# A change to a kernel

A Trainium2 kernel in raw Bass. Each change is traced through the code before it is run; then its result is given, and at the end why.

## The inputs

From the reference program:

~~~python
D_MODEL = 1024
BATCH = 1
SEQ = 512
DEPTH = 2
DEC_BATCH = 1
DEC_SEQ = 32
PAST_LEN = 256
CHUNK = 64
PLE_DIM = 256
EPS = 1e-6
GM_CHUNK = 128
GM_GROUPS = 8
GM_DIM = D_MODEL
GM_GDIM = GM_DIM // GM_GROUPS
SSM_HEADS = 16
SSM_HEAD_DIM = 64
SSM_DIM = SSM_HEADS * SSM_HEAD_DIM
SSM_GROUPS = 2
SSM_STATE = 128
SSM_CONV = 4
SSM_CONV_DIM = SSM_DIM + 2 * SSM_GROUPS * SSM_STATE
RET_HEADS = 8
RET_DK = 128
RET_DV = 256
RET_QK = RET_HEADS * RET_DK
RET_V = RET_HEADS * RET_DV
ROPE_BASE = 10000.0
D_FF = 2816
FFN_CONV = 3
IN0 = 2 * GM_DIM + SSM_DIM + SSM_CONV_DIM + SSM_HEADS
MIX0 = GM_DIM + SSM_DIM
IN1 = 2 * RET_QK + 2 * RET_V
SPLIT0 = (GM_DIM, 2 * GM_DIM, 2 * GM_DIM + SSM_DIM, 2 * GM_DIM + SSM_DIM + SSM_CONV_DIM)
SPLIT1 = (RET_QK, 2 * RET_QK, 2 * RET_QK + RET_V)
kernel_name = 'chunk_causal_gmlp_ssd_retention_convffn_step'
~~~

The reference program's inputs, by name, type and shape:

~~~text
x_prompt: float32 [1, 512, 1024]
x_sample: float32 [1, 32, 1024]
state_ssm_conv: float32 [1, 3, 1536]
state_ssm: float32 [1, 16, 64, 128]
state_ret: float32 [1, 8, 128, 256]
state_ffn_conv: float32 [2, 1, 2, 2816]
p_prompt: float32 [2, 1, 512, 256]
p_sample: float32 [2, 1, 32, 256]
norm_mix: float32 [2, 1024]
norm_ffn: float32 [2, 1024]
norm_ple: float32 [2, 1024]
norm_final: float32 [1024]
l0_w_in: float32 [1024, 4624]
gm_v_gain: float32 [1024]
gm_w_s: float32 [8, 128, 128]
gm_b_s: float32 [8, 128]
ssm_conv_w: float32 [4, 1536]
ssm_conv_b: float32 [1536]
ssm_dt_bias: float32 [16]
ssm_a_log: float32 [16]
ssm_d: float32 [16]
ssm_norm: float32 [1024]
l0_w_out: float32 [2048, 1024]
l1_w_in: float32 [1024, 6144]
ret_norm: float32 [2048]
l1_w_out: float32 [2048, 1024]
ffn_w_gate: float32 [2, 1024, 2816]
ffn_w_up: float32 [2, 1024, 2816]
ffn_conv_w: float32 [2, 3, 2816]
ffn_conv_b: float32 [2, 2816]
ffn_w_down: float32 [2, 2816, 1024]
ple_w_gate: float32 [2, 1024, 1024]
ple_w_proj: float32 [2, 256, 1024]
~~~

## The kernel

This version passes the check below. Parts that the changes do not touch are left out, as marked.

~~~python
import numpy as np
P = 128
TP, TS = 512, 32
T = TP + TS
HALF = 256
D = 1024
KD = D // P
D_FF = 2816
FT = D_FF // P
FFN_PARTS = (8, 8, 6)
GROUPS = 8
SH, SP_, SN = 16, 64, 128
XBC = (SH * SP_ + 2 * 2 * SN) // P
RH, RDK, RDV = 8, 128, 256
PAST = 256
CH = 128
NC = TP // CH
EPS = 1e-6
RING = 4
# ... lines 20 to 30 left out
    for layer in range(2):
        if layer:
            t += [("heads_a", 30, 8, 1), ("ret_a", 8, 8, 1), ("heads_b", 18, 8, 1), ("ret_b", 8, 8, 1)]
        for part, n in enumerate(FFN_PARTS):
# ... lines 35 to 39 left out
        self.name, self.slabs, self.kt, self.m, self.s0, self.g0 = name, slabs, kt, m, slab0, group0
# ... lines 41 to 49 left out
class At:
    def __init__(self, c, k=0, i=None):
        self.c, self.k, self.i = c, k, i
    def __add__(self, n):
        return At(self.c + n, self.k, self.i)
    def __mul__(self, n):
        return At(self.c * n, self.k * n, self.i)
    def div(self, n):
        assert self.k % n == 0
        return At(self.c // n, self.k // n, self.i)
    def mod(self, n):
        assert self.k % n == 0
        return self.c % n
    @property
    def v(self):
        return self.c if self.i is None or not self.k else self.i * self.k + self.c
def each(eng, count, body, per=4, peel=0, least=3):
    for n in range(peel):
        body(At(n))
    turns = (count - peel) // per
    if turns >= least:
        with eng.Fori(0, turns) as i:
            for j in range(per):
                body(At(peel + j, per, i))
    else:
        turns = 0
    for n in range(peel + turns * per, count):
        body(At(n))
def build(nc, A, O):
# ... lines 79 to 81 left out
    F = mybir.dt.float32
    R = mybir.dt.float32r
# ... lines 84 to 87 left out
    PH, NSLABS = phases()
# ... lines 89 to 99 left out
    with ctx:
        def sb(name, cols, dt=F):
            return ctx.enter_context(nc.sbuf_tensor(name, [P, cols], dt))
        sems = {}
        def sem(name):
            if name not in sems:
                sems[name] = ctx.enter_context(nc.semaphore(name))
            return sems[name]
        x = sb("x", KD * T)
        op_hi, op_lo = [sb("op0_hi", KD * T, R)], [sb("op0_lo", KD * T, R)]
        early = nc.sbuf_base
        op_hi.append(sb("op1_hi", KD * T, R))
        op_lo.append(sb("op1_lo", KD * T, R))
        ARENA = 15200
        arena = sb("arena", ARENA)
        ssq = sb("ssq", T)
        u_g = nc.alloc_sbuf_tensor_at("u_g", [P, KD * T], F, offset=early)
        v_tok = nc.alloc_sbuf_tensor_at("v_tok", [P, GROUPS * VT], F, offset=early + 4 * KD * T)
        SLAB = 8 * P
        w_raw = sb("w_raw", RING * SLAB)
        w_hi = sb("w_hi", RING * SLAB, R)
        w_lo = sb("w_lo", RING * SLAB, R)
        vec = sb("vec", NVEC)
        rstd = sb("rstd", T)
        ident = sb("ident", P)
        ones = sb("ones", P)
# ... lines 126 to 132 stand in the diff
        head_rows = sb("head_rows", 3 * SH)
        a_row = sb("a_row", SH)
        conv_state = sb("conv_state", XBC * 3)
        conv_tail = sb("conv_tail", XBC * 6)
        w_dt = sb("w_dt", 8 * SH)
# ... lines 138 to 143 stand in the diff
            def take(self, n):
                v = arena[:, self.at:self.at + n]
                self.at += n
                assert self.at <= ARENA, self.at
                return v
        V_OVER = GROUPS * VT - KD * T
        bc_tok = arena[:, 0:512]
        NP_ = (NC + 1) * SH
# ... lines 152 to 155 left out
        gain_rows = r.take(D)
        p_a, p_b, p_c = (r.take(NP_) for _ in range(3))
# ... lines 158 to 162 left out
        w_spatial, bs_pad = r.take(D), r.take(D)
        dt_t = r.take(T)
        r = Region(temps)
        x_tok, xs, xsd, y_tok, mix = (r.take(n) for n in (D, D, D, D, 2 * 512))
# ... lines 167 to 177 left out
        p_proj = r.take(KD * T)
        p_raw = p_proj[:, 0:2 * T]
        gate_t = r.take(2 * T)
# ... lines 181 to 195 left out
        proj = ctx.enter_context(nc.psum_tensor("proj", [P, 4, 512], F))
        Q = ctx.enter_context(nc.psum_tensor("Q", [P, 4, 512], F))
        w_loaded = [sem(f"w_loaded{i}") for i in range(RING)]
        w_hi_done, w_lo_done = sem("w_hi_done"), sem("w_lo_done")
        tile_done = sem("tile_done")
        tile_read = sem("tile_read")
        consts_in = sem("consts_in")
        stored = sem("stored")
        def part(buf, n, lo, size, pitch=T):
            if isinstance(n, int):
                return buf[:, n * pitch + lo:n * pitch + lo + size]
            return buf[:, ds((n * pitch + lo).v, size)]
        def col(table, n):
            return vec[:, ds((n + VEC[table]).v, 1)] if not isinstance(n, int) else vec[:, VEC[table] + n:VEC[table] + n + 1]
# ... lines 210 to 213 left out
        def out_prompt(g, rows=P):
            q = g.mod(2)
            return proj[0:rows, 2 * q:2 * q + 2, 0:HALF]
        def out_sample(g, rows=P):
# ... lines 218 to 220 left out
        def nsem(kind):
            return sem("norm_" + kind)
        def ncount(name, kind, n):
            before = NORMS.index(name) * RISES[kind]
            return (n + before).v if isinstance(n, At) else n + before
        def slab(pe, ph, n, ops, ready=None, k0=0, ks=None):
            s = n + ph.s0
            slot = s.mod(RING)
            ks = range(ph.kt) if ks is None else ks
            if 0 in ks:
                pe.wait_ge(w_lo_done, (s + 1).v)
            for m in range(ph.m):
                g = (n * ph.m) + (ph.g0 + m)
                if 0 in ks and (g.k or g.c >= 2):
                    pe.wait_ge(tile_read, (g + -1).v)
                for k in ks:
                    if ready:
                        pe.wait_ge(ready[0], ready[1] + k)
                    lo = slot * SLAB + (k * ph.m + m) * P
                    passes = ((w_hi, op_hi[ops]), (w_hi, op_lo[ops]), (w_lo, op_hi[ops]))
                    for j, (w, o) in enumerate(passes):
                        for half in range(2):
                            size = HALF if half == 0 else HALF + TS
                            at = (k0 + k) * T + half * HALF
                            last = nc.tensor.matmul(proj[:, 2 * g.mod(2) + half, 0:size], w[:, lo:lo + P],
                                                    o[:, at:at + size], start=(k == 0 and j == 0),
                                                    stop=(k == ph.kt - 1 and j == 2))
                if ph.kt - 1 in ks:
                    last.then_inc(tile_done, 1)
        def mean_square(pe, name, free=()):
            pe.wait_ge(nsem("ssq"), ncount(name, "ssq", KD))
            for s_, v_ in free:
                pe.wait_ge(s_, v_)
            nc.tensor.matmul(Q[:, 2, 0:HALF], ones[:, :], ssq[:, 0:HALF], start=True, stop=True)
            nc.tensor.matmul(Q[:, 3, 0:HALF + TS], ones[:, :], ssq[:, HALF:T], start=True, stop=True)\
                .then_inc(nsem("ms"), 1)
        def split_high(act, s):
            width = phase_of(s.c).width
            slot = s.mod(RING)
            act.wait_ge(w_loaded[slot], (s.div(RING) * 16 + 16).v)
            c = slot * SLAB
            nc.scalar.activation(w_hi[:, c:c + width], w_raw[:, c:c + width], ACT.Copy).then_inc(w_hi_done, 1)
        def split_ahead(act, ph, n):
            s = n + ph.s0
            if not n.k and s.c + RING >= NSLABS:
                return
            g = (n * ph.m) + (ph.g0 + ph.m)
            act.wait_ge(tile_done, g.v)
            split_high(act, s + RING)
        def each_ahead(act, ph, body, per=4, peel=0):
            nxt = phase_of(ph.s0 + ph.slabs)
# ... lines 272 to 277 left out
        def act_root(act, name):
            act.wait_ge(nsem("ms"), ncount(name, "ms", 1))
            nc.scalar.activation(rstd_root[:, 0:HALF], Q[:, 2, 0:HALF], ACT.Sqrt, bias=eps[:, 0:1], scale=1.0 / D)
            nc.scalar.activation(rstd_root[:, HALF:T], Q[:, 3, 0:HALF + TS], ACT.Sqrt, bias=eps[:, 0:1],
                                 scale=1.0 / D).then_inc(nsem("root"), 1)
        def dve_rstd(dve, name):
            dve.wait_ge(nsem("root"), ncount(name, "root", 1))
            nc.vector.reciprocal(rstd[:, :], rstd_root[:, :]).then_inc(nsem("rstd"), 1)
            dve.wait_ge(nsem("rstd"), ncount(name, "rstd", 1))
        def act_operand(act, name, n, src):
            gain, ops = NORM[name]
            nc.scalar.activation(part(op_hi[ops], n, 0, T), src, ACT.Copy, scale=col(gain, n))\
                .then_inc(nsem("hi"), 1)
            act_square(act, name, n, src)
        def act_square(act, name, n, src):
            q = n.mod(2)
            if n.k or n.c >= 2:
                act.wait_ge(nsem("ssq"), ncount(name, "ssq", n + -1))
            nc.scalar.activation(sq[:, q * T:(q + 1) * T], src, ACT.Square).then_inc(nsem("sq"), 1)
        def dve_operand(dve, name, n, src):
            gain, ops = NORM[name]
            dve.wait_ge(nsem("hi"), ncount(name, "hi", n + 1))
            nc.vector.scalar_tensor_tensor(out=part(op_lo[ops], n, 0, T), in0=src, scalar=col(gain, n),
                                           in1=part(op_hi[ops], n, 0, T), op0=ALU.mult, op1=ALU.subtract)\
                .then_inc(nsem("lo"), 1)
        def pool_squares(pool, name, before):
            if before:
                pool.wait_ge(nsem("ms"), ncount(before, "ms", 1))
            nc.gpsimd.memset(ssq[:, :], 0.0).then_inc(nsem("zero"), 1)
            pool.wait_ge(nsem("zero"), ncount(name, "zero", 1))
        def pool_square(pool, name, n):
            q = n.mod(2)
            pool.wait_ge(nsem("sq"), ncount(name, "sq", n + 1))
            if n.k or n.c >= 1:
                pool.wait_ge(nsem("ssq"), ncount(name, "ssq", n))
            nc.gpsimd.tensor_tensor(ssq[:, :], ssq[:, :], sq[:, q * T:(q + 1) * T], ALU.add)\
                .then_inc(nsem("ssq"), 1)
        def split_low(pool, s):
            width = phase_of(s.c).width
            c = s.mod(RING) * SLAB
            pool.wait_ge(w_hi_done, (s + 1).v)
            nc.gpsimd.tensor_tensor(w_lo[:, c:c + width], w_raw[:, c:c + width], w_hi[:, c:c + width],
                                    ALU.subtract).then_inc(w_lo_done, 1)
        def low_ahead(pool, ph, n):
            s = n + (ph.s0 + RING)
            if n.k or s.c < NSLABS:
                split_low(pool, s)
        block = ctx.enter_context(nc.Block())
# ... lines 326 to 331 stand in the diff
        SSD_PIECES = ((1, 1, 5, 2, 2),) * NC + ((1, 1, 5, 2, 3),)
        SSD_MIXED = ((), (2,), (3,), (5,), (6,))
        SSD_END = ((1,), (), (4,), (), (7,))
        LAYER = ("n_ffn0", "n_ffn1")
        PLE = ("n_ple0", "n_ple1")
        N_CONSTS = 7
        def heads(eng, head, between, drain=None):
            head("heads_a", At(0), 0)
# ... lines 340 to 348 left out
        def _(sp):
            def load(dst, src):
                sp.dma_start(dst, src).then_inc(consts_in, 16)
            def weights(name, done=0):
                ph = PH[name]
                def one(n):
                    s = n + ph.s0
                    slot = s.mod(RING)
                    if s.k or s.c >= RING:
                        sp.wait_ge(w_lo_done, (s + (1 - RING)).v)
                    src = A["w_" + ph.name][ds(n.v, 1), :, :] if n.k else A["w_" + ph.name][n.c:n.c + 1, :, :]
                    sp.dma_start(w_raw[:, slot * SLAB:slot * SLAB + ph.width],
                                 src.rearrange("a p w -> (a p) w")).then_inc(w_loaded[slot], 16)
# ... lines 362 to 366 left out
            def store(dst, src):
                sp.dma_start(dst, src).then_inc(stored, 16)
# ... lines 369 to 372 left out
            sp.dma_start(vec[:, :], A["vec"]).then_inc(sem("vec_in"), 16)
            for k in range(1, KD, 2):
                sp.dma_start(x[:, k * T:(k + 1) * T], A["x"][:, k * T:(k + 1) * T]).then_inc(sem(f"x_in{k}"), 16)
# ... lines 376 to 380 left out
            sp.dma_start(gain_rows, A["gain_rows"]).then_inc(sem("gain_in"), 16)
# ... lines 382 to 384 left out
            for dst, name in ((w_spatial, "w_spatial"), (bs_pad, "bs_pad")):
                sp.dma_start(dst, A[name]).then_inc(sem("gm_in"), 16)
            sp.dma_start(s_sample, A["ssm_state"]).then_inc(sem("s_in_loaded"), 16)
            weights("v", RING)
# ... lines 389 to 391 left out
            sp.wait_ge(sem("conv_tailed"), XBC)
            store(O["conv_tail"], conv_tail[:, :])
            sp.wait_ge(sem("s_new"), 4 * (NC + 1))
            store(O["ssm_prompt"], s_prompt)
            store(O["ssm_sample"], s_sample)
            for name in ("down00", "gu01"):
                weights(name)
            for layer in range(2):
# ... lines 400 to 403 left out
                    weights("ret_b")
                    weights("gu10")
                    weights("down10")
                    weights("gu11")
                weights(f"down{layer}1")
                weights(f"gu{layer}2")
                weights(f"down{layer}2")
                weights(f"pp{layer}")
# ... lines 412 to 419 stand in the diff
        @block.gpsimd
        def _(pool):
            sub, mul = ALU.subtract, ALU.mult
            def phase(name, job=None, per=4):
                def one(n):
                    low_ahead(pool, PH[name], n)
                    if job:
                        job(n)
                each_ahead(pool, PH[name], one, per)
            pool_squares(pool, "n_in", None)
            for n in range(RING):
# ... lines 431 to 433 left out
            phase("v")
            phase("u")
            phase("xbc")
            low_ahead(pool, PH["outa"], At(0))
# ... lines 438 to 460 left out
            for layer in range(2):
                if layer:
# ... lines 463 to 470 left out
                    heads(pool, head, lambda: phase("ret_a"))
                    pool_squares(pool, "n_ffn1", "n_mix1")
                    phase("ret_b", lambda n: pool_square(pool, "n_ffn1", n))
                off = 0
                for part_, nt in enumerate(FFN_PARTS):
                    gu = PH[f"gu{layer}{part_}"]
                    def gated(n, off=off, gu=gu):
# ... lines 478 to 482 left out
                        pool.wait_ge(tile_read, (n + (gu.g0 - 2)).v)
                        nc.gpsimd.tensor_tensor(fsgr[:, q * T:(q + 1) * T], fsg[:, q * T:(q + 1) * T], rstd[:, :],
                                                mul).then_inc(sem("f_scaled"), 1)
                    phase(f"gu{layer}{part_}", gated)
                    if part_ == 2:
                        pool_squares(pool, PLE[layer], LAYER[layer])
                        phase(f"down{layer}2", lambda n: pool_square(pool, PLE[layer], n))
                    else:
                        phase(f"down{layer}{part_}")
                    off += nt
# ... lines 493 to 499 stand in the diff
                ins = nc.scalar.activation(dst, src, f, **kw)
                if signal:
                    ins.then_inc(sem(signal), 1)
                return ins
            def phase(name, job=None, per=4, peel=0):
                def one(n):
                    split_ahead(act, PH[name], n)
                    if job:
                        job(n)
                each_ahead(act, PH[name], one, per, peel)
            def updated(name, g0):
                def job(n):
                    act.wait_ge(tile_read, (n + (g0 + 1)).v)
# ... lines 513 to 519 left out
            for k in range(KD):
                act.wait_ge(sem(f"x_in{k}"), 16)
                run(part(op_hi[0], k, 0, T), part(x, k, 0, T), ACT.Copy, scale=col("mix0", k)).then_inc(nsem("hi"), 1)
# ... lines 523 to 539 left out
            for n in range(KD):
# ... lines 541 to 543 left out
                else:
                    act.wait_ge(tile_read, PH["v"].g0 + n + 1)
# ... lines 546 to 552 left out
            for n in range(KD):
# ... lines 554 to 556 left out
                act.wait_ge(tile_read, PH["u"].g0 + n + 1)
# ... lines 558 to 579 left out
            def conv_first(n):
# ... lines 581 to 583 left out
                act.wait_ge(tile_read, PH["xbc"].g0 + n + 1)
                run(conv[:, q * (T + 3):(q + 1) * (T + 3)], xpad[:, at:at + T + 3], ACT.Identity, "x_tap",
                    bias=col("ssm_b", n), scale=col("ssm_w", n))
# ... lines 587 to 605 left out
            def chunk(p, rows):
# ... lines 607 to 628 left out
                for half in range(2):
                    act.wait_ge(sem("y_turned"), 2 * p + half + 1)
                    dst = xbc[:, 4 * half * T:4 * (half + 1) * T].rearrange("p (f t) -> p f t", f=4)
                    src = four(Q[:, half, :])
# ... lines 633 to 651 left out
            for layer in range(2):
                if layer:
# ... lines 654 to 664 left out
                    def turn4(h):
                        act.wait_ge(sem("r_state"), (h * 5 + 5).v)
                        for name, src in (("ret_prompt", s_hist[:, (NC - 1) * RDV:]), ("ret_sample", s_out)):
                            dst = O[name][ds(h.v, 1), :, :].rearrange("a p e -> (a p) e") if h.k else O[name][h.c, :, :]
                            act.dma_start(dst, src).then_inc(sem("ret_stored"), 16)
# ... lines 670 to 677 left out
                    def head(name, h, h0):
                        n = (h + -h0) * 6
                        g0 = n + PH[name].g0
# ... lines 681 to 683 left out
                        last = not h.k and h.c == RH - 1
                        for r_ in range(6):
# ... lines 686 to 698 left out
                            act_wait = (g0 + (r_ + 1)).v
                            if r_ < 2:
                                act.wait_ge(tile_read, act_wait)
# ... lines 702 to 705 left out
                            elif r_ >= 4:
                                act.wait_ge(tile_read, act_wait)
                                gt = g_s[:, (r_ - 4) * T:(r_ - 3) * T]
# ... lines 709 to 713 left out
                    heads(act, head, lambda: phase("ret_a"), drain)
# ... lines 715 to 717 left out
                for part_, nt in enumerate(FFN_PARTS):
                    gu = PH[f"gu{layer}{part_}"]
                    def gate_up(n, off=off, gu=gu):
# ... lines 721 to 734 left out
                        else:
                            act.wait_ge(tile_read, (n + (gu.g0 + 1)).v)
# ... lines 737 to 739 left out
                    if layer == 0 and part_ == 0:
                        act.wait_ge(stored, 16 * 3)
# ... lines 742 to 747 left out
                    if part_ == 2:
                        act.wait_ge(sem(f"p_in{layer}"), 16)
                        run(op_hi[HID[layer]][:, 6 * T:8 * T], p_raw, ACT.Copy, "p_hi")
                        down = PH[f"down{layer}2"]
                        phase(down.name, updated(PLE[layer], down.g0))
                    else:
                        phase(f"down{layer}{part_}")
                    off += nt
                phase(f"pp{layer}")
                act_root(act, PLE[layer])
                nxt = ("n_mix1", "n_out")[layer]
                def gate_job(n):
                    q = n.mod(2)
                    act.wait_ge(tile_read, (n + (PH[f"gate{layer}"].g0 + 1)).v)
                    gt = gate_t[:, q * T:(q + 1) * T]
                    run(gt, gt, ACT.Sigmoid, "g_sig")
                    act.wait_ge(sem("gate_added"), (n + (1 + layer * KD)).v)
                    if layer == 0:
# ... lines 766 to 773 stand in the diff
            def mm(out, w, o, start=True, stop=True):
                return nc.tensor.matmul(out, w, o, start=start, stop=stop)
            def phase(name, ops, ready=None, per=4, hook=None, k0=0, start=0):
                ph = PH[name]
                def one(n):
                    slab(pe, ph, n, ops, ready, k0)
                    if hook and not n.k and n.c == 0:
                        hook()
                each(pe, ph.slabs, one, per, peel=4 if hook else 0, least=2)
            def norm(name):
                def hook():
                    mean_square(pe, name)
                return hook
            def v_turn(g):
# ... lines 788 to 792 left out
                if g == 1:
                    pe.wait_ge(nsem("root"), ncount("n_in", "root", 1))
# ... lines 795 to 797 left out
                nc.tensor.transpose(Q[0:TS, 2 * q + 1, 0:P], v[:, TP:T], ident[:, :]).then_inc(sem("v_turned"), 1)
            def first_slab():
                def one_pass(w, o, j, signal):
                    for k in range(KD):
                        if signal:
                            pe.wait_ge(signal, k + 1)
                        for half in range(2):
                            size = HALF if half == 0 else HALF + TS
                            at = k * T + half * HALF
                            last = mm(proj[:, half, 0:size], w[:, k * P:(k + 1) * P], o[:, at:at + size],
# ... lines 808 to 813 left out
                one_pass(w_hi, op_hi[0], 0, nsem("hi"))
                one_pass(w_hi, op_lo[0], 1, nsem("lo"))
                pe.wait_ge(w_lo_done, 1)
                one_pass(w_lo, op_hi[0], 2, None).then_inc(tile_done, 1)
# ... lines 818 to 829 left out
            pe.wait_ge(tile_read, DT_GROUP - 1)
            pe.wait_ge(sem("wdt_lo"), 1)
            qd_ = DT_GROUP % 2
            for k in range(KD):
                for j, (w, o) in enumerate(((w_dt_hi, op_hi[0]), (w_dt_hi, op_lo[0]), (w_dt_lo, op_hi[0]))):
                    for half in range(2):
                        size = HALF + TS * half
                        at = k * T + half * HALF
                        last = mm(proj[0:SH, 2 * qd_ + half, 0:size], w[:, k * SH:(k + 1) * SH], o[:, at:at + size],
                                  start=(k == 0 and j == 0), stop=(k == KD - 1 and j == 2))
            last.then_inc(tile_done, 1)
            def spatial(g):
# ... lines 842 to 845 left out
                bias = bs_pad[:, g * P:(g + 1) * P]
# ... lines 847 to 854 left out
            def cs_sums():
# ... lines 856 to 858 left out
                mm(Q[:, 2, 128 + NC * SH:128 + NP_], ones[0:TS, :], da[0:TS, NC * SH:NP_]).then_inc(sem("cs_mm"), 1)
            for n in range(KD):
# ... lines 861 to 863 left out
                elif n == 1:
                    pe.wait_ge(tile_read, DT_GROUP + 1)
                    pe.wait_ge(sem("gm_sq"), KD - 1)
                    pe.wait_ge(sem("v_gained"), KD - 1)
                    for c in range(NC + 1):
                        rows = CH if c < NC else TS
                        last = nc.tensor.transpose(Q[0:rows, 0, c * SH:(c + 1) * SH], dt_t[0:SH, c * CH:c * CH + rows],
# ... lines 871 to 891 left out
            def chunk(p, rows):
                c = NC if p == 0 else p - 1
                cols = lambda f: xbc[:, f * T + c * CH:f * T + c * CH + rows]
# ... lines 895 to 901 left out
                for half in range(2):
                    for f in range(4):
                        last = nc.tensor.transpose(Q[0:rows, half, f * P:(f + 1) * P], cols(4 * half + f), ident[:, :])
# ... lines 905 to 909 left out
                for g in range(2):
                    last = mm(Q[0:rows, 2, 256 + g * P:256 + g * P + rows], cols(8 + g), cols(10 + g))
                last.then_inc(sem("x_turned"), 1)
                def rows_of_cs(b):
# ... lines 914 to 918 left out
                    for j in range(4):
                        h = hc + 4 * b + j
                        last = mm(Q[0:rows, bank, j * P:j * P + rows], da[0:rows, h:h + 1].broadcast_to([rows, rows]),
                                  tri[0:rows, 0:rows])
                    last.then_inc(sem("cs_rows"), 1)
                def diagonal(b):
# ... lines 925 to 927 left out
                    for j in range(4):
                        h = 4 * b + j
                        m = mix[0:rows, (b % 2) * 512 + j * P:(b % 2) * 512 + j * P + rows]
                        last = mm(Q[0:rows, b // 2, (h % 8) * SP_:(h % 8 + 1) * SP_], m,
# ... lines 932 to 955 left out
                for half in range(2):
                    pe.wait_ge(sem("y_full"), 2 * p + half + 1)
                    for f in range(4):
                        last = nc.tensor.transpose(Q[:, half, f * P:f * P + rows],
# ... lines 960 to 967 left out
            phase("outb", 1, (nsem("lo"), ncount("n_yb", "lo", 1)), hook=norm("n_yb"))
            for layer in range(2):
                if layer:
                    def turn1(h):
                        pe.wait_ge(sem("r_kq"), (h * 2 + 2).v)
                        pe.wait_ge(sem("r_mix"), (h * 4 + 1).v)
                        for c in range(NC):
                            t = slice(c * CH, (c + 1) * CH)
                            last = mm(Q[:, 0, t], k_t[:, t], q_t[:, t])
                        last.then_inc(sem("r_scores"), 1)
                        mm(Q[0:TS, 1, 0:TS], k_t[:, TP:T], q_t[:, TP:T])
                        nc.tensor.transpose(Q[0:TS, 1, P:2 * P], k_t[:, TP:T], ident[:, :])
                        for c in range(NC):
                            t = slice(c * CH, (c + 1) * CH)
                            last = nc.tensor.transpose(Q[:, 2, t], k_t[:, t], ident[:, :])
                        last.then_inc(sem("r_kturn"), 1)
                    def turn2(h):
# ... lines 985 to 989 left out
                        for e in range(2):
                            last = nc.tensor.transpose(Q[0:TS, 1, e * P:(e + 1) * P], v_t[:, e * T + TP:(e + 1) * T],
                                                       ident[:, :])
                        last.then_inc(sem("r_vturn"), 1)
                    def turn3(h):
# ... lines 995 to 1000 left out
                        mm(Q[:, 1, 0:RDV], k_tok[0:TS, NC * RDK:], rv_tok[0:TS, NC * RDV:]).then_inc(sem("r_kv"), 1)
                    def turn4(h):
# ... lines 1003 to 1010 left out
                        mm(out, qd[:, TP:T], s_in, start=False).then_inc(sem("r_y"), 1)
                    def turn5(h):
# ... lines 1013 to 1017 left out
                        for e in range(2):
                            at = NC * RDV + e * P
                            last = nc.tensor.transpose(Q[:, 1, e * TS:(e + 1) * TS], yn[0:TS, at:at + P],
                                                       ident[0:TS, 0:TS])
                        last.then_inc(sem("r_yturn"), 1)
                    turns = (turn1, turn2, turn3, turn4, turn5)
                    def head(name, h, h0):
                        n = (h + -h0) * 6
                        first = not h.k and h.c == 0
                        last = not h.k and h.c == RH - 1
                        for r_ in range(6):
# ... lines 1029 to 1036 left out
                            slab(pe, PH[name], n + r_, 1, (nsem("lo"), ncount("n_mix1", "lo", 1)) if first and r_ == 0 else None)
# ... lines 1038 to 1040 left out
                    def early(n, ks):
                        slab(pe, PH["ret_b"], At(n), 0, ready_b, ks=ks)
# ... lines 1043 to 1050 left out
                    heads(pe, head, lambda: phase("ret_a", 0, (sem("r_mlo"), 1)), drain)
# ... lines 1052 to 1055 left out
                off = 0
                for part_, nt in enumerate(FFN_PARTS):
                    if part_ == 0:
                        phase(f"gu{layer}0", 1 - HID[layer], (nsem("lo"), ncount(LAYER[layer], "lo", 1)), hook=norm(LAYER[layer]))
                    else:
                        phase(f"gu{layer}{part_}", 1 - HID[layer])
                    phase(f"down{layer}{part_}", HID[layer], (sem("f_lo"), layer * FT + off + 1))
                    off += nt
# ... lines 1064 to 1071 stand in the diff
            stt = nc.vector.scalar_tensor_tensor
            dve_rstd(dve, "n_mix1")
            nc.vector.memset(mv, 1.0)
            nc.vector.memset(token[:, 0:1], 0.0).then_inc(sem("r_mix"), 1)
            dve.wait_ge(sem("tables_in"), 16 * 6)
            def table(b, h):
                return b[:, ds((h * CH).v, CH)] if h.k else b[:, h.c * CH:(h.c + 1) * CH]
            def turn1(h):
                over = lambda b: b.unsqueeze(1).broadcast_to([P, NC, CH])
# ... lines 1081 to 1086 left out
                nc.vector.tensor_scalar(k_tok[0:TS, NC * RDK:], Q[0:TS, 1, P:2 * P], col("kdec_s", h)[0:TS, :], None,
# ... lines 1088 to 1091 left out
            def turn3(h):
# ... lines 1093 to 1095 left out
                for c in range(1, NC):
                    dve.wait_ge(sem("r_state"), (h * 5 + c).v)
                    stt(out=s_hist[:, c * RDV:(c + 1) * RDV], in0=s_hist[:, (c - 1) * RDV:c * RDV],
                        scalar=col("g_chunk", h), in1=Q[:, 2 + c // 2, (c % 2) * RDV:(c % 2 + 1) * RDV],
                        op0=mul, op1=add).then_inc(sem("r_state"), 1)
# ... lines 1101 to 1103 left out
            def turn4(h):
# ... lines 1105 to 1119 left out
                nc.vector.reciprocal(sd, sd).then_inc(sem("r_norm"), 1)
# ... lines 1121 to 1138 left out
            def rope(h, r_, g):
# ... lines 1140 to 1142 left out
                dve.wait_ge(tile_read, (g + 1).v)
# ... lines 1144 to 1146 left out
                tt(dst, dst, rot_sw, add).then_inc(sem("r_kq"), 1)
            def head(name, h, h0):
# ... lines 1149 to 1152 left out
                last = not h.k and h.c == RH - 1
# ... lines 1154 to 1173 left out
            heads(dve, head, lambda: each(dve, KD, lambda n: add_to_x(group("ret_a", n), n)), drain)
            def last(n):
                add_to_x(group("ret_b", n), n)
                dve_operand(dve, "n_ffn1", n, part(x, n, 0, T))
            each(dve, KD, last)
        @block.vector
        def _(dve):
            add, sub, mul = ALU.add, ALU.subtract, ALU.mult
            tt = nc.vector.tensor_tensor
            stt = nc.vector.scalar_tensor_tensor
            def scaled(g, dst, signal=None, rows=P, factor=None, f_at=0):
                by = rstd if factor is None else factor
                dve.wait_ge(tile_done, (g + 1).v)
                a = tt(two(dst(0, TP)), out_prompt(g, rows), two(by[0:rows, f_at:f_at + TP]), mul)
                if signal:
                    a.then_inc(sem(signal), 1)
                tt(dst(TP, TS), out_sample(g, rows), by[0:rows, f_at + TP:f_at + T], mul).then_inc(tile_read, 1)
            def add_to_x(g, n):
                dve.wait_ge(tile_done, (g + 1).v)
                tt(two(part(x, n, 0, TP)), out_prompt(g), two(part(x, n, 0, TP)), add)
                tt(part(x, n, TP, TS), out_sample(g), part(x, n, TP, TS), add).then_inc(tile_read, 1)
# ... lines 1195 to 1200 stand in the diff
                nc.vector.memset(pad[rows, :, TP:VT], 0.0).then_inc(sem("v_padded"), 1)
            dve.wait_ge(sem("vec_in"), 16)
            for k in range(KD):
                dve_operand(dve, "n_in", At(k), part(x, k, 0, T))
            def v_raw(n):
                dve.wait_ge(tile_done, n + 1)
                b = v_buf[:, n * T:(n + 1) * T]
                nc.vector.tensor_copy(two(b[:, 0:TP]), out_prompt(At(n)))
                nc.vector.tensor_copy(b[:, TP:T], out_sample(At(n))).then_inc(tile_read, 1)
            dve.wait_ge(nsem("zero"), 1)
            for k in range(KD):
                q = k % 2
                dve.wait_ge(nsem("sq"), k + 1)
                if k:
                    dve.wait_ge(nsem("ssq"), k)
                tt(ssq[:, :], ssq[:, :], sq[:, q * T:(q + 1) * T], add).then_inc(nsem("ssq"), 1)
            v_raw(0)
            v_raw(1)
            dve_rstd(dve, "n_in")
            for n in range(2):
                b = v_buf[:, n * T:(n + 1) * T]
                dve.wait_ge(tile_read, n + 1)
                tt(b, b, rstd[:, :], mul).then_inc(sem("v_scaled"), 1)
# ... lines 1224 to 1253 left out
            spread = lambda row: row.unsqueeze(1).broadcast_to([P, NC + 1, SH])
            def dt_bias():
# ... lines 1256 to 1260 left out
                tt(by_head(dt_b), by_head(dt_b), spread(head_rows[:, 0:SH]), add).then_inc(sem("dt_bias"), 1)
# ... lines 1262 to 1357 left out
            def chunk(p, rows):
# ... lines 1359 to 1398 left out
                for g in range(2):
                    half = slice(g * 512, (g + 1) * 512)
# ... lines 1401 to 1403 left out
                for g in range(2):
                    half = slice(g * 512, (g + 1) * 512)
# ... lines 1406 to 1412 left out
                for g in range(2):
                    dve.wait_ge(sem("st_mm"), 2 * p + g + 1)
                    dve.wait_ge(sem("s_new"), 4 * p + g + 1)
                    half = slice(g * 512, (g + 1) * 512)
# ... lines 1417 to 1431 left out
            def outb_body(n):
                scaled(group("outb", n), lambda c, w: z_buf[:, c:c + w])
                dve.wait_ge(tile_read, (group("outb", n) + 1).v)
                tt(part(x, n, 0, T), part(x, n, 0, T), z_buf[:, 0:T], add).then_inc(sem("outb_added"), 1)
                dve_operand(dve, "n_ffn0", n, part(x, n, 0, T))
            each(dve, KD, outb_body)
            for layer in range(2):
# ... lines 1439 to 1446 left out
                for part_, nt in enumerate(FFN_PARTS):
                    gu = f"gu{layer}{part_}"
                    def gate_up(n, off=off, gu=gu):
                        t = n.div(2) + (off + layer * FT)
                        q = n.div(2).mod(2)
                        if n.mod(2) == 0:
# ... lines 1453 to 1462 left out
                            for tap in range(3):
                                dve.wait_ge(sem("f_steps"), (t * 5 + (2 + tap)).v)
                                src = gpad[:, at + tap:at + tap + T + 2]
                                w = col(f"fw{layer}", t + (tap - layer) * FT)
                                if tap == 0:
                                    dve.wait_ge(tile_read, (group(gu, n) + 1).v)
# ... lines 1469 to 1472 left out
                        else:
# ... lines 1474 to 1477 left out
                            gate = fsgr[:, q * T:(q + 1) * T]
                            tt(two(h[:, 0:TP]), out_prompt(g_), two(gate[:, 0:TP]), mul)
                            tt(h[:, TP:T], out_sample(g_), gate[:, TP:T], mul).then_inc(tile_read, 1)
# ... lines 1481 to 1487 left out
                    else:
# ... lines 1489 to 1491 left out
                        def last_down(n):
                            add_to_x(group(down, n), n)
                            dve_operand(dve, PLE[layer], n, part(x, n, 0, T))
                        each(dve, KD, last_down)
                    off += nt
                def pp_body(n):
                    for m in range(2):
                        g_ = n * 2 + (PH[f"pp{layer}"].g0 + m)
                        f = n * 2 + m
                        dve.wait_ge(tile_done, (g_ + 1).v)
                        nc.vector.tensor_copy(two(part(p_proj, f, 0, TP)), out_prompt(g_))
                        nc.vector.tensor_copy(part(p_proj, f, TP, TS), out_sample(g_)).then_inc(tile_read, 1)
                each(dve, 4, pp_body)
                dve_rstd(dve, PLE[layer])
                nxt = ("n_mix1", "n_out")[layer]
                def gate_body(n):
                    q = n.mod(2)
                    gt = gate_t[:, q * T:(q + 1) * T]
                    scaled(group(f"gate{layer}", n), lambda c, w: gt[:, c:c + w])
                    dve.wait_ge(sem("g_sig"), (n + (1 + layer * KD)).v)
                    tt(gt, gt, part(p_proj, n, 0, T), mul).then_inc(sem("g_mul"), 1)
                    dve.wait_ge(sem("g_mul"), (n + (1 + layer * KD)).v)
# ... lines 1514 to 1524 stand in the diff
    from concourse.bass_utils import run_bass_kernel_spmd
    a = {k: np.asarray(v) for k, v in inputs.items()}
    def tokens(prompt, sample):
        both = np.concatenate([prompt, sample], 0)
        return both.T.reshape(-1, P, T).transpose(1, 0, 2).reshape(P, -1)
    def features(v):
        v = v.reshape(-1, v.shape[-1] // P, P)
# ... lines 1532 to 1538 left out
    arrays["w_u"], arrays["w_v"] = slabs(w0[:, 0:D], 8), slabs(w0[:, D:2 * D], 8)
    arrays["w_z"] = slabs(w0[:, 2 * D:3 * D], 8)
    arrays["w_xbc"] = slabs(w0[:, 3 * D:3 * D + XBC * P], 8)
    arrays["w_dt"] = w0[:, 3 * D + XBC * P:].reshape(KD, P, SH).transpose(1, 0, 2).reshape(P, -1)
    arrays["w_outa"], arrays["w_outb"] = slabs(a["l0_w_out"][0:D], 8), slabs(a["l0_w_out"][D:], 8)
    q, k, v, g = (slabs(w, 8) for w in (w1[:, 0:D], w1[:, D:2 * D], w1[:, 2 * D:4 * D], w1[:, 4 * D:6 * D]))
# ... lines 1545 to 1548 left out
    for layer in range(2):
        off = 0
        for part, nt in enumerate(FFN_PARTS):
            cols = slice(off * P, (off + nt) * P)
# ... lines 1553 to 1571 left out
    scale = f32(RDK) ** f32(-0.5)
# ... lines 1573 to 1590 left out
    rows = np.concatenate([a["ssm_dt_bias"], a["ssm_a_log"], a["ssm_d"]])
# ... lines 1592 to 1603 left out
    A = {n: nc.dram_tensor("in_" + n, v.shape, mybir.dt.float32, kind="ExternalInput").ap() for n, v in arrays.items()}
    O = {n: nc.dram_tensor("out_" + n, s, mybir.dt.float32, kind="ExternalOutput").ap() for n, s in outs.items()}
# ... lines 1606 to 1615 left out
~~~

## The check

Each version is built for the chip and then run in the instruction-level simulator with its race detector on. The run must end, and the outputs must be finite and agree with the reference within bounds. A version can fail by a data race, a semaphore race, a deadlock, NaN or inf, wrong values, a read of memory that it has not written, or a refusal by the build. The simulator fills memory that was never written with NaN and refuses most reads of bytes that still belong to an earlier tile.

## Change 1, to the kernel above

~~~diff
--- before.py
+++ after.py
@@ -126,7 +126,8 @@
         tri = sb("tri", P)
         neg = sb("neg", P)
         sq = sb("sq", 2 * T)
-        eps = sb("eps", 1)
+        eps_pad = sb("eps", 2 * NC + 3)
+        eps = eps_pad[:, 0:1]
         token = sb("token", 2)
         ffn_state = sb("ffn_state", 2 * FT * 2)
         ffn_tail = sb("ffn_tail", 2 * FT * 4)
@@ -138,6 +139,7 @@
         w_dt_hi = sb("w_dt_hi", 8 * SH, R)
         w_dt_lo = sb("w_dt_lo", 8 * SH, R)
         rstd_root = sq[:, 0:T]
+        r_tok, zeros = eps_pad[:, 1:NC + 2], eps_pad[:, NC + 2:2 * NC + 3]
         class Region:
             def __init__(self, at=0):
                 self.at = at
@@ -326,6 +328,9 @@
         NORM = {"n_in": ("mix0", 0), "n_yb": ("ssm_norm", 1), "n_ffn0": ("ffn0", 0), "n_ple0": ("ple0", 0),
                 "n_mix1": ("mix1", 1), "n_ffn1": ("ffn1", 1), "n_ple1": ("ple1", 1)}
         HID = (1, 0)
+        Y_POOL = 3
+        LAST_TILE = KD - 1
+        HALVES = ((0, HALF, (0, 1)), (HALF, HALF + TS, (2, 3, 4)))
         U_FIRST = 4
         WARM = 8
         V_SCALED = {1: (0, 1, 2), 3: (3, 4, 5), 4: (6, 7)}
@@ -412,8 +417,8 @@
                 weights(f"gate{layer}")
             sp.wait_ge(sem("f_tailed"), 2 * FT)
             store(O["ffn_tail"], ffn_tail[:, :])
-            for k in range(KD):
-                sp.wait_ge(sem("y_out"), k + 1)
+            for k in range(Y_POOL, KD):
+                sp.wait_ge(sem("y_out"), KD - Y_POOL + k - Y_POOL + 1)
                 store(O["y"][:, k * T:(k + 1) * T], p_proj[:, k * T:(k + 1) * T])
             sp.wait_ge(stored, 16 * (4 + KD))
             sp.wait_ge(sem("gm_v_out"), 16)
@@ -493,7 +498,16 @@
                 phase(f"pp{layer}")
                 nxt = ("n_mix1", "n_out")[layer]
                 pool_squares(pool, nxt, PLE[layer])
-                phase(f"gate{layer}", lambda n: pool_square(pool, nxt, n))
+                if layer == 0:
+                    phase("gate0", lambda n: pool_square(pool, nxt, n))
+            for n in range(LAST_TILE):
+                pool_square(pool, "n_out", At(n))
+            pool.wait_ge(sem("x_scaled"), Y_POOL)
+            for half, (lo, size, chunks) in enumerate(HALVES):
+                pool.wait_ge(sem("r_copied"), half + 1)
+                for k in range(Y_POOL):
+                    nc.gpsimd.tensor_tensor(part(p_proj, k, lo, size), part(x, k, lo, size), rstd[:, lo:lo + size], mul)\
+                        .then_inc(sem("y_pool"), 1)
         @block.scalar
         def _(act):
             def run(dst, src, f, signal=None, **kw):
@@ -766,8 +780,38 @@
                         act_operand(act, nxt, n, part(x, n, 0, T))
                     else:
                         act_square(act, nxt, n, part(x, n, 0, T))
-                phase(f"gate{layer}", gate_job)
-                act_root(act, nxt)
+                        if n.c < Y_POOL:
+                            act.wait_ge(nsem("sq"), ncount(nxt, "sq", n + 1))
+                            xg = part(x, n, 0, T)
+                            run(xg, xg, ACT.Copy, "x_scaled", scale=col("final", n))
+                if layer == 0:
+                    phase("gate0", gate_job)
+                    act_root(act, nxt)
+                else:
+                    for n in range(LAST_TILE):
+                        split_ahead(act, PH["gate1"], At(n))
+                        gate_job(At(n))
+            at = LAST_TILE % 2 * T
+            act.wait_ge(nsem("ssq"), ncount("n_out", "ssq", LAST_TILE - 1))
+            for half, (lo, size, chunks) in enumerate(HALVES):
+                act.wait_ge(sem("last_out"), half + 1)
+                gt = gate_t[:, at + lo:at + lo + size]
+                run(gt, gt, ACT.Sigmoid, "last_sig")
+                if half == 0:
+                    act.wait_ge(sem("last_added"), 1)
+                    run(sq[:, at + lo:at + lo + size], part(x, LAST_TILE, lo, size), ACT.Square, "last_sq")
+            run(token[:, 1:2], eps[:, :], ACT.Sqrt)
+            for half, (lo, size, chunks) in enumerate(HALVES):
+                act.wait_ge(sem("last_ms"), half + 1)
+                r = slice(chunks[0], chunks[-1] + 1)
+                nc.scalar.activation(r_tok[:, r], Q[:, half, r], ACT.Sqrt, bias=eps[:, 0:1], scale=1.0 / D)\
+                    .then_inc(sem("last_root"), 1)
+            for half, (lo, size, chunks) in enumerate(HALVES):
+                act.wait_ge(sem("r_spread"), half + 1)
+                run(rstd[:, lo:lo + size], Q[:, 2 + half, 0:size], ACT.Copy, "r_copied")
+            for k in range(Y_POOL):
+                act.wait_ge(sem("y_pool"), Y_POOL + k + 1)
+                act.dma_start(O["y"][:, k * T:(k + 1) * T], p_proj[:, k * T:(k + 1) * T]).then_inc(stored, 16)
             act.wait_ge(sem("ret_stored"), 1 + 32 * RH)
         @block.tensor
         def _(pe):
@@ -1064,8 +1108,51 @@
                 pe.wait_ge(sem("p_lo"), layer + 1)
                 phase(f"pp{layer}", HID[layer], k0=6)
                 mean_square(pe, PLE[layer])
-                phase(f"gate{layer}", 1 - HID[layer], (nsem("lo"), ncount(PLE[layer], "lo", 1)))
-            mean_square(pe, "n_out")
+                ready = (nsem("lo"), ncount(PLE[layer], "lo", 1))
+                if layer == 0:
+                    phase("gate0", 1 - HID[0], ready)
+                else:
+                    for n in range(LAST_TILE):
+                        slab(pe, PH["gate1"], At(n), 1 - HID[1], ready if n == 0 else None)
+            def last_slab():
+                ph, ops = PH["gate1"], 1 - HID[1]
+                g = ph.g0 + LAST_TILE
+                lo = (ph.s0 + LAST_TILE) % RING * SLAB
+                pe.wait_ge(w_lo_done, ph.s0 + LAST_TILE + 1)
+                pe.wait_ge(tile_read, g - 1)
+                passes = ((w_hi, op_hi[ops]), (w_hi, op_lo[ops]), (w_lo, op_hi[ops]))
+                for half, (at, size, chunks) in enumerate(HALVES):
+                    for k in range(KD):
+                        for j, (w, o) in enumerate(passes):
+                            last = mm(proj[:, 2 * (g % 2) + half, 0:size], w[:, lo + k * P:lo + (k + 1) * P],
+                                      o[:, k * T + at:k * T + at + size], start=(k == 0 and j == 0),
+                                      stop=(k == KD - 1 and j == 2))
+                    last.then_inc(sem("last_half"), 1)
+            def token_sums(half, chunks, src, at):
+                for c in chunks:
+                    rows = CH if c < NC else TS
+                    mm(Q[0:rows, half, c:c + 1], src[:, at + c * CH:at + c * CH + rows], ones[:, 0:1], start=False,
+                       stop=False)
+            def spread(half, chunks):
+                pe.wait_ge(sem("last_rstd"), half + 1)
+                for c in chunks:
+                    rows = CH if c < NC else TS
+                    to = (c - chunks[0]) * CH
+                    last = mm(Q[:, 2 + half, to:to + rows], r_tok[0:rows, c:c + 1].broadcast_to([rows, P]),
+                              ident[0:rows, 0:rows])
+                last.then_inc(sem("r_spread"), 1)
+            last_slab()
+            pe.wait_ge(sem("zeros_set"), 1)
+            pe.wait_ge(nsem("ssq"), ncount("n_out", "ssq", LAST_TILE))
+            for half, (at, size, chunks) in enumerate(HALVES):
+                cols = slice(chunks[0], chunks[-1] + 1)
+                mm(Q[:, half, cols], ident[:, :], zeros[:, cols], stop=False)
+                token_sums(half, chunks, ssq, 0)
+                pe.wait_ge(sem("last_sq"), half + 1)
+                token_sums(half, chunks, sq, LAST_TILE % 2 * T)
+                mm(Q[:, half, cols], ident[:, :], zeros[:, cols], start=False).then_inc(sem("last_ms"), 1)
+            for half, (at, size, chunks) in enumerate(HALVES):
+                spread(half, chunks)
         def retention_dve(dve, scaled, add_to_x, group):
             add, sub, mul = ALU.add, ALU.subtract, ALU.mult
             tt = nc.vector.tensor_tensor
@@ -1195,6 +1282,7 @@
             def group(name, n):
                 return (At(n) if isinstance(n, int) else n) + PH[name].g0
             nc.vector.memset(rstd[:, :], 0.0).then_inc(sem("warm"), 1)
+            nc.vector.memset(zeros, 0.0).then_inc(sem("zeros_set"), 1)
             nc.vector.memset(eps[:, :], EPS).then_inc(sem("eps_set"), 1)
             pad = v_tok[:, :].rearrange("p (g e) -> p g e", g=GROUPS)
             for rows in (slice(TS, 2 * TS), slice(2 * TS, P)):
@@ -1514,11 +1602,45 @@
                     tt(part(x, n, 0, T), part(x, n, 0, T), gt, add).then_inc(sem("gate_added"), 1)
                     if layer == 0:
                         dve_operand(dve, nxt, n, part(x, n, 0, T))
-                each(dve, KD, gate_body)
-            dve_rstd(dve, "n_out")
-            for k in range(KD):
-                stt(out=part(p_proj, k, 0, T), in0=part(x, k, 0, T), scalar=col("final", k), in1=rstd[:, :],
-                    op0=mul, op1=mul).then_inc(sem("y_out"), 1)
+                each(dve, KD if layer == 0 else LAST_TILE, gate_body)
+            at = LAST_TILE % 2 * T
+            q = (PH["gate1"].g0 + LAST_TILE) % 2
+            def last_out(half):
+                lo, size, _ = HALVES[half]
+                dve.wait_ge(sem("last_half"), half + 1)
+                tt(gate_t[:, at + lo:at + lo + size], proj[:, 2 * q + half, 0:size], rstd[:, lo:lo + size], mul)\
+                    .then_inc(sem("last_out"), 1)
+            def last_add(half):
+                lo, size, _ = HALVES[half]
+                gt = gate_t[:, at + lo:at + lo + size]
+                xt = part(x, LAST_TILE, lo, size)
+                dve.wait_ge(sem("last_sig"), half + 1)
+                tt(gt, gt, part(p_proj, LAST_TILE, lo, size), mul).then_inc(sem("last_mul"), 1)
+                dve.wait_ge(sem("last_mul"), half + 1)
+                tt(xt, xt, gt, add).then_inc(sem("last_added"), 1)
+            def last_rstd(half):
+                _, _, chunks = HALVES[half]
+                r = r_tok[:, chunks[0]:chunks[-1] + 1]
+                dve.wait_ge(sem("last_root"), half + 1)
+                nc.vector.reciprocal(r, r).then_inc(sem("last_rstd"), 1)
+            def outputs(half, tiles):
+                lo, size, _ = HALVES[half]
+                dve.wait_ge(sem("r_copied"), half + 1)
+                for k in tiles:
+                    stt(out=part(p_proj, k, lo, size), in0=part(x, k, lo, size), scalar=col("final", k),
+                        in1=Q[:, 2 + half, 0:size], op0=mul, op1=mul).then_inc(sem("y_out"), 1)
+            last_out(0)
+            last_add(0)
+            last_out(1)
+            last_add(1)
+            dve.wait_ge(sem("last_added"), 2)
+            lo, size, _ = HALVES[1]
+            xt = part(x, LAST_TILE, lo, size)
+            tt(sq[:, at + lo:at + lo + size], xt, xt, mul).then_inc(sem("last_sq"), 1)
+            last_rstd(0)
+            last_rstd(1)
+            outputs(0, range(Y_POOL, KD))
+            outputs(1, range(Y_POOL, KD))
 def kernel(**inputs):
     import concourse.bacc as bacc
     import concourse.mybir as mybir
~~~

### Trace

Step 1. The diff, hunk by hunk.
- Constants: `eps` becomes column 0 of an 11-column `eps_pad` (NC = 4). `r_tok` is columns 1:6 and `zeros` is columns 6:11.
- Names: Y_POOL = 3, LAST_TILE = 7, HALVES = (0, 256, chunks 0-1) and (256, 288, chunks 2-4).
- SP: `y` stores cover k = 3..7 with new `y_out` counts.
- Pool: layer 1 loses `phase("gate1", ...)`. It gains seven `pool_square` calls and six products into `p_proj` (`y_pool`).
- ACT: `x_scaled`, a gate1 loop over 7 tiles with `split_ahead`, a split tail (`last_sig`, `last_sq`, `last_root`, `r_copied`), and three stores.
- PE: seven gate1 slabs, then `last_slab`, token sums in Q banks 0 and 1, and spreads in Q banks 2 and 3.
- DVE: memset of `zeros`, `gate_body` over 7 tiles, `last_*` functions, and `outputs` reading Q.

Step 2. Constants. 1 + 5 + 5 = 11 columns, so the three views are disjoint. `zeros` is written by the DVE memset signalling `zeros_set`, and PE waits for it. `r_tok` half 0 is [:, 1:3] of the pad and half 1 is [:, 3:6], written by ACT's Sqrt before DVE's reciprocal (`last_root`). Growth is 40 bytes per partition. NVEC is left out, so the SBUF total cannot be formed.

Step 3. SP and store counts. `outputs` raises `y_out` 5 + 5 = 10 times in half-major order. At k = 3 the wait is 8 - 3 + 3 - 3 + 1 = 6, the first tile of half 1. At k = 7 it is 10, the last. Stores to `y` are 5 from SP and 3 from ACT, so 8 feed `stored`, which matches `16 * (4 + KD)`.

Step 4. Pool, the removed block. The removed `phase` ran, for each n, `low_ahead(pool, PH[name], n)` and then the job. Which increments go with it? `low_ahead` forms `s = n + (ph.s0 + RING)` and, if `s.c < NSLABS`, calls `split_low`, the writer of `w_lo` and the source of `w_lo_done`. Let G be gate1's `s0`. Gate1 has 8 one-tile slabs, as `each(dve, KD, gate_body)` with `group("gate1", n)` implies, and is the last weight phase in SP's order, so NSLABS = G + 8. Formerly n = 0..3 split slabs G+4..G+7, and n = 4..7 split nothing.

Step 5. Does anything else split those four? The replacement loop is only `pool_square(pool, "n_out", At(n))`, whose body waits for `sq` and `ssq` and adds into `ssq`. The earlier `phase("pp1")` runs four slabs (`each(dve, 4, pp_body)`). Its last `low_ahead` has s = (G - 4) + 3 + 4 = G + 3. Thus `w_lo_done` ends at G + 4, one per slab 0..G+3. The omitted lines of `each_ahead` divide a phase's own turns. They are called for pp1, whose body reaches G + 3 at most, and no call for gate1 remains on Pool. The printed code after the loop has no `split_low` either. ACT did keep its counterpart: `split_ahead(act, PH["gate1"], At(n))` raises `w_hi_done` up to G + 8. Only the low half is missing.

Step 6. PE on gate1, by hand. `slab` runs `pe.wait_ge(w_lo_done, (s + 1).v)` whenever 0 is in `ks`.
- n = 0: needs G + 1, met.
- n = 3: needs G + 4, met by pp1's last split.
- n = 4: needs G + 5. The maximum is G + 4, so PE stops here.
- `last_slab` would need G + 8, equally unreachable.

Step 7. What hangs behind it. Tile g0 + 4 never raises `tile_done`, so DVE's `scaled` for n = 4 waits. ACT's `gate_job(At(4))` waits for `tile_read`, and Pool's `pool_square` n = 4 waits for the fifth n_out `sq`. No engine that still moves can increment `w_lo_done`. SP loads G+4..G+7 after `w_lo_done` values G+1..G+4, so the data arrives and is simply never split low.

Step 8. Could an earlier race come first in the part that does run? Reached new accesses include ACT's scaling of `x` tiles 0..2. It follows `gate_added` for that tile, which is DVE's last access to it there, and the wait on `sq` covers ACT's own square. `dve_operand` is limited to layer 0, so nothing else reads that tile meanwhile. The `ssq` adds that run follow the zero memset by its `zero` count and each other by `ssq` counts. The removed `mean_square` and `act_root` are never reached in this version.

Step 9. The tail, briefly.
- `sq` slot 1: ACT waits for six n_out adds, so the n = 5 read is finished. DVE's half-1 square follows `last_sig` 2, which is after that wait.
- `rstd` overwrite: ACT copies after `r_spread`, which lies behind the roots and squares, hence behind both `last_out` reads.
- PSUM sums: each half has its own bank and opens with a zero matmul with start set; later ones use `start=False`. The Trainium skill's PSUM page gives this accumulation after one clearing matmul per bank. Columns written over all 128 partitions first give defined values under the 32-row chunk.
- `y_pool`: half-major, 3 + 3, and ACT's waits 4, 5, 6 fit.
- New Pool operands are all SBUF, and PSUM is read only by DVE and ACT, which is legal.

Step 10. Weighing. The tail arithmetic closes, but it is not reached. The missing `low_ahead` for gate1 leaves `w_lo_done` four short on every schedule, and PE's wait for G + 5 cannot be met. The remaining uncertainty is the unseen phase table and space total. The forecast is a deadlock at the fifth slab of gate1.

Verdict before the run: it deadlocks (chance of passing: 3 in 100).

### Result

The version deadlocked.

~~~text
DeadlockException: Deadlock detected!
simulate(): machine quiescent with 18 timeline(s) still parked — deadlock:
  core 0 I-13586: parked on SemWait { wait: SyncWait { sync_type: semaphore, id: 105, ant_name: Some("w_lo_done"), wait_mode: sem_ge_imm, wait_value: Some(273), wait_reg: None }, receive_overhead_ns: 12 }
  core 0 I-1633: parked on SemWait { wait: SyncWait { sync_type: semaphore, id: 133, ant_name: Some("norm_sq"), wait_mode: sem_ge_imm, wait_value: Some(61), wait_reg: None }, receive_overhead_ns: 8 }
  core 0 I-16762: parked on SemWait { wait: SyncWait { sync_type: semaphore, id: 106, ant_name: Some("tile_done"), wait_mode: sem_ge_imm, wait_value: Some(282), wait_reg: None }, receive_overhead_ns: 7 }
[cut]
~~~

## Trying a fix

Steps 4 to 6 found this: Pool's bare `pool_square` loop replaced `phase("gate1", ...)` and lost `low_ahead`. PE's parked wait, `w_lo_done` 273, is G + 5 with G = 268; `norm_sq` 61 is Pool's and `tile_done` 282 DVE's, both for tile 4. The message is cut there.

~~~diff
--- before.py
+++ after.py
@@ -502,4 +502,5 @@
                     phase("gate0", lambda n: pool_square(pool, nxt, n))
             for n in range(LAST_TILE):
+                low_ahead(pool, PH["gate1"], At(n))
                 pool_square(pool, "n_out", At(n))
             pool.wait_ge(sem("x_scaled"), Y_POOL)
~~~

For n = 0..3 `low_ahead` splits slabs 272 to 275, so `w_lo_done` reaches 276, which `last_slab` needs; for n = 4..6 its guard skips. ACT's matching `split_ahead` raises `w_hi_done` after the tile that used the slot, and Pool keeps the old order, so no new cycle appears. No space is added. The tail now runs for the first time; its PSUM sums and `last_sq`, raised by two engines, are the main risk, though their orders close by hand. Chance of passing: 87 in 100.

The patched version passed the check.

The pass confirms that the four slabs now get their low half, and the tail ran for the first time; it was not run on a chip. The patch cures the fault and gives up no part of the change. The try assigns `norm_sq` 61 to Pool and `tile_done` 282 to DVE outright; both rest on left-out tables of norms and phases, so they are likely readings.

## Why change 1 failed

The rule comes from the code: a `wait_ge` needs as many increments as it counts, and here each increment also stands for data that PE reads. Before the change, Pool's `phase` call ran `low_ahead` on each trip, which supplied both. A chip would hang too, since no engine issues the missing increments; the Trainium skill's "Debugging Trainium Hangs" lists unsatisfiable semaphore waits as a cause. Not run on a chip.

The trace in hindsight. The forecast was right. Steps 4, 5 and 6 decided it and hold: what left with the removed `phase`, where the count ends, and which slab stops PE. Step 4 inferred eight one-tile slabs and gate1's last place without the phase table, and step 5 relied on the left-out body of `each_ahead`; the results agree with both. The space total left open in step 2 is answered by the simulation having started. The failing run did not exercise the tail checks of step 9, but the patched version, with the same tail, passed.

To carry over. When a phase helper is replaced by a bare loop over its job, list everything the helper did per trip, here the look-ahead weight split, and recount each semaphore it raised up to the consumer's last wait on every engine.
